# A change to a kernel

A Trainium2 kernel in raw Bass. Each change is traced through the code before it is run; then its result is given, and at the end why.

## The inputs

From the reference program:

~~~python
D_MODEL = 1024
BATCH = 1
SEQ = 128
DEPTH = 1
DEC_BATCH = 1
DEC_SEQ = 256
PAST_LEN = 128
GRID_W = 64
N_HEADS = 8
HEAD_DIM = 64
V_DIM = 2 * HEAD_DIM
AXIS_DIM = HEAD_DIM // 2
ROPE_THETA = 10000.0
N_FOURIER_GROUPS = 4
FOURIER_GROUP = D_MODEL // N_FOURIER_GROUPS
D_FF = 2816
N_EXPERTS = 8
TOP_K = 2
Q_BLOCK = 128
EPS = 1e-6
SUBLN_EPS = 1e-5
N_MOD = 6
LAMBDA_INIT_0 = 0.8 - 0.6 * math.exp(-0.3 * 0)
kernel_name = "hybrid_diffattn_fnet_prefix_diffusion_step"
F32 = jnp.float32
_drawn_inputs = setup_inputs
def setup_inputs(seed: int = 0) -> dict:
    key = jax.random.key(seed)
    ks = iter(jax.random.split(key, 40))
    nrm = lambda shape, s: jax.random.normal(next(ks), shape, F32) * s
    gain = lambda n: 1.0 + 0.02 * jax.random.normal(next(ks), (n,), F32)
    d = D_MODEL
    inv_d = d ** -0.5
    return {
        "x_prompt": nrm((BATCH, SEQ, d), 1.0),
        "x_sample": nrm((DEC_BATCH, DEC_SEQ, d), 1.0),
        "c": nrm((DEC_BATCH, d), 1.0),
        "cache_k_0": nrm((DEC_BATCH, PAST_LEN, N_HEADS, 2 * HEAD_DIM), 1.0),
        "cache_v_0": nrm((DEC_BATCH, PAST_LEN, N_HEADS, V_DIM), 1.0),
        "c_ctx": nrm((d,), 1.0),
        "ada_w_0": nrm((d, N_MOD * d), 0.5 * inv_d),
        "ada_b_0": nrm((N_MOD * d,), 0.02),
        "norm1_g_0": gain(d),
        "norm2_g_0": gain(d),
        "w_qkv_0": nrm((d, 3 * N_HEADS * 2 * HEAD_DIM), inv_d),
        "lambda_q1_0": nrm((HEAD_DIM,), 0.1),
        "lambda_k1_0": nrm((HEAD_DIM,), 0.1),
        "lambda_q2_0": nrm((HEAD_DIM,), 0.1),
        "lambda_k2_0": nrm((HEAD_DIM,), 0.1),
        "subln_g_0": gain(V_DIM),
        "w_o_0": nrm((N_HEADS * V_DIM, d), inv_d),
        "w_gu_0": nrm((d, 2 * D_FF), inv_d),
        "w_down_0": nrm((D_FF, d), D_FF ** -0.5),
        "ada_w_1": nrm((d, N_MOD * d), 0.5 * inv_d),
        "ada_b_1": nrm((N_MOD * d,), 0.02),
        "norm1_g_1": gain(d),
        "norm2_g_1": gain(d),
        "w_fourier_1": nrm((d, d), inv_d),
        "w_router_1": nrm((d, N_EXPERTS), inv_d),
        "w_gu_e_1": nrm((N_EXPERTS, d, 2 * D_FF), inv_d),
        "w_down_e_1": nrm((N_EXPERTS, D_FF, d), D_FF ** -0.5),
        "final_norm_g": gain(d),
    }
def setup_inputs(seed=0):
    import zlib
    import numpy as np
    out = dict(_drawn_inputs(seed))
    spreads = {}
    factors = {'norm1_g_0': 3.117,
     'norm2_g_0': 5.082,
     'lambda_k1_0': 3.571,
     'lambda_q2_0': 3.299,
     'lambda_k2_0': 4.447,
     'subln_g_0': 8.0,
     'norm1_g_1': 52.994,
     'norm2_g_1': 8.987,
     'final_norm_g': 9.599,
     'cache_k_0': 8.0,
     'cache_v_0': 8.0}
    for name, (base, spread) in spreads.items():
        noise = np.random.default_rng([zlib.crc32(name.encode()), seed]).standard_normal(out[name].shape)
        drawn = base * np.exp(spread * noise) if base else spread * noise
        out[name] = __import__('jax').numpy.asarray(drawn.astype(out[name].dtype))
    for name, factor in factors.items():
        out[name] = (out[name] * factor).astype(out[name].dtype)
    return out
~~~

## The kernel

This version passes the check below. Parts that the changes do not touch are left out, as marked.

~~~python
from contextlib import ExitStack
import numpy as np
import concourse.bass as bass
from concourse import mybir
F32 = mybir.dt.float32
F32R = mybir.dt.float32r
I32 = mybir.dt.int32
U32 = mybir.dt.uint32
ALU = mybir.AluOpType
ACT = mybir.ActivationFunctionType
AX = mybir.AxisListType
P = 128
D = 1024
# ... lines 14 to 19 stand in the diff
D_FF = 2816
N_EXP = 8
FFC = D_FF // 256
# ... lines 23 to 25 left out
SCALE = HD ** -0.5
HALF = 512
UNIT = 2048
RAW = 6
RING = 3
def ffn_units():
    out = []
    for c in range(FFC):
        out += [("gu", c, 0), ("gu", c, 1)]
        if c:
            out.append(("down", c - 1, 0))
# ... lines 37 to 61 stand in the diff
SPLIT_AT = [u for u, it in enumerate(STREAM) if it[0] != "ada"]
ADA_AT = [u for u, it in enumerate(STREAM) if it[0] == "ada"]
QKV0, WO0 = 0, len(QKV_UNITS)
FFN0 = WO0 + 4
WF0 = FFN0 + NU
# ... lines 67 to 70 left out
PER_PAIR = 2 * NU
# ... lines 72 to 78 left out
def build(nc, t):
    with ExitStack() as ctx:
        def sb(name, shape, dt=F32, stack=ctx):
            return stack.enter_context(nc.sbuf_tensor(name, shape, dt))
        def sem(name):
            return ctx.enter_context(nc.semaphore(name))
        ps = ctx.enter_context(nc.psum_tensor("ps", [P, 8, HALF], F32))
        raw = sb("raw", [P, RAW, UNIT])
# ... lines 87 to 93 stand in the diff
        tri = sb("tri", [P, P])
        ones = sb("ones", [P, 1])
# ... lines 96 to 100 left out
        modv = sb("modv", [P, 6, 2, KC, 2])
        mod_a = sb("mod_a", [P, 4, KC, 2])
# ... lines 103 to 153 left out
            return (sb("qT", [P, 2, TOK], F32, s), sb("kT", [P, 2, HALF], F32, s),
                    sb("prob", [P, 2, 2, TOK], F32, s), sb("amap", [P, 2, TOK], F32, s),
                    sb("aT", [P, 2, TOK], F32, s))
        h_hi, h_lo = over(phase_h)
        qT, kT, prob, amap, aT = over(phase_attn)
        def dense(s):
            sb("skip_h", [P, 2, KC, TOK], F32, s)
            h32 = sb("h32", [P, KC, TOK], F32, s)
# ... lines 162 to 171 left out
            with ExitStack() as q:
                ff_hi = sb("ff_hi", [P, 2, 2, TOK], F32R, q)
                ff_lo = sb("ff_lo", [P, 2, 2, TOK], F32R, q)
                tnh = sb("tnh", [P, 2, TOK], F32, q)
                hb = sb("hb", [P, 2, TOK], F32, q)
# ... lines 177 to 181 left out
        def one_or_other(s):
            with ExitStack() as q:
                xe = sb("xe", [P, 2, 2, KC, P], F32R, q)
            with ExitStack() as q:
                more = (sb("x_tok", [P, KC, P], F32, q), sb("x_hT", [P, 2, P], F32, q), sb("x_y", [P, D], F32, q))
# ... lines 187 to 199 left out
        qbuf = xn
        obuf = xn
        yacc = xn
        f_cos = xn
        final_g = mrow[:, 0:2, :].rearrange("p a n -> p (a n)")
        raw_loaded = [sem(f"raw_loaded{i}") for i in range(RAW)]
        hi_ready, lo_ready, unit_used, ada_used = map(sem, ("hi_ready", "lo_ready", "unit_used", "ada_used"))
# ... lines 207 to 219 stand in the diff
        o_sq, o_sum, o_ms, o_rs, on_ready = map(sem, ("o_sq", "o_sum", "o_ms", "o_rs", "on_ready"))
        gbc_ps, gbc_sb, proj_acc = map(sem, ("gbc_ps", "gbc_sb", "proj_acc"))
        tanh_ready, ffh_ready, ffhi_ready, fflo_ready, y_ps, y_added = map(
            sem, ("tanh_ready", "ffh_ready", "ffhi_ready", "fflo_ready", "y_ps", "y_added"))
        dft1_ps, dft1_act, dft1_dve, dft2_ps, ft_hi, ft_lo = map(
            sem, ("dft1_ps", "dft1_act", "dft1_dve", "dft2_ps", "ft_hi", "ft_lo"))
        logit_ps, logit_sb, r_neg, r_exp, mask_ready, pos_ps, pos_sb, gate_ready = map(
            sem, ("logit_ps", "logit_sb", "r_neg", "r_exp", "mask_ready", "pos_ps", "pos_sb", "gate_ready"))
        tokT_ps, tok_hi_ready, tok_lo_ready, zeroed = map(sem, ("tokT_ps", "tok_hi_ready", "tok_lo_ready", "zeroed"))
        cols_ready, sel_ready, selT_ps, selT_sb, rows_ps, rows_sb, xe_ps, xe_hi_ready, xe_lo_ready = map(
            sem, ("cols_ready", "sel_ready", "selT_ps", "selT_sb", "rows_ps", "rows_sb", "xe_ps", "xe_hi_ready",
# ... lines 231 to 262 left out
        def nth(i, j, c):
            return 2 * FFC * i + FFC * j + c
# ... lines 265 to 270 stand in the diff
                dst = slot_view(slot, kind)
                if kind == "ada":
# ... lines 273 to 284 left out
            for u, (kind, a, b) in enumerate(STREAM):
                if u >= RAW:
                    before = u - RAW
# ... lines 288 to 334 left out
        def wait_moe_loaded(eng, i, m):
            s = (MOE_U0 + m) % RAW
            more = moe_slot_total[s] * (m // PER_PAIR)
            eng.wait_ge(raw_loaded[s], moe_loaded[m % PER_PAIR] + more + moe_slot_total[s] * i)
        @block.gpsimd
        def _(pool):
            def load_bias(g):
# ... lines 342 to 348 stand in the diff
            load_bias(0)
            for r, name in enumerate(("lambda_q1_0", "lambda_k1_0", "lambda_q2_0", "lambda_k2_0")):
                pool.dma_start(lamv[:, r, :], t[name].partition_broadcast(P)).then_inc(lam_loaded, 16)
# ... lines 352 to 391 left out
            def norm_pool(n):
                for k in range(TILES):
                    pool.wait_ge(ssq_ready, 3 * n + k + 1)
                    pool.tensor_scalar(msq[:, n, k:k + 1], ssq[:, n, k:k + 1], 1.0 / D, EPS,
                                       ALU.mult, ALU.add).then_inc(msq_ready, 1)
                    pool.wait_ge(msq_ready, 3 * n + k + 1)
                    pool.tensor_tensor(rstd[:, n, k:k + 1], msq[:, n, k:k + 1], mhalf[:, 0:1],
                                       ALU.pow).then_inc(rstd_ready, 1)
# ... lines 400 to 410 stand in the diff
            pool.dma_start(iota[:], t["iota"]).then_inc(route_loaded, 16)
# ... lines 412 to 422 stand in the diff
                                   ALU.mult, ALU.add).then_inc(o_ms, 1)
                pool.wait_ge(o_ms, k + 1)
# ... lines 425 to 442 stand in the diff
            act.dma_start(ident[:], t["ident"]).then_inc(ident_loaded, 16)
            row = 0
            for name, n in (("c_ctx", 8), ("c", 8), ("norm1_g_0", 8), ("norm2_g_0", 8),
                            ("norm1_g_1", 8), ("norm2_g_1", 8), ("subln_g_0", 1)):
                src = t[name] if name != "c" else t[name].rearrange("b n -> (b n)")
                act.dma_start(vecs[row:row + n, :], src.rearrange("(k p) -> k p", p=P)).then_inc(vecs_loaded, 16)
# ... lines 449 to 451 left out
            def split_hi(s):
                u = SPLIT_AT[s]
                wait_loaded(act, u)
                if s >= RING:
                    act.wait_ge(unit_used, s - RING + 1)
                act.activation(ring_hi[:, s % RING, :], raw[:, u % RAW, :], ACT.Copy).then_inc(hi_ready, 1)
            def x_ready(n, k):
                if n == 0:
                    act.wait_ge(x_loaded, 32)
                else:
                    act.wait_ge(x_upd, 6 * n - 3 + k + 1)
            def norm_act(n, turned, split, gate_no):
                for k in range(TILES):
                    x_ready(n, k)
                    act.activation(xn[:, k, :], x[:, k, :], ACT.Square,
                                   accum_out=ssq[:, n, k:k + 1]).then_inc(ssq_ready, 1)
# ... lines 468 to 480 stand in the diff
                act.wait_ge(x_upd, 6 * q) if q else act.wait_ge(o_sb, 24)
                for j in range(4):
                    act.wait_ge(gbc_ps, 4 * q + j + 1)
# ... lines 484 to 486 left out
            act.activation(cond_t[:].rearrange("p c k -> p (c k)"), vecsT[:, 0:16], ACT.Tanh,
                           scale=0.5).then_inc(cond_tanh, 1)
# ... lines 489 to 495 stand in the diff
                if s + 2 < len(QKV_UNITS):
                    split_hi(QKV0 + s + 2)
# ... lines 498 to 512 left out
            def exps(i):
                n = P if i % 3 == 0 else TOK
                act.wait_ge(negmax, i + 1)
                if i >= 2:
                    act.wait_ge(a_ready, i - 1)
                for m in range(2):
                    ins = act.activation(prob[:, i % 2, m, 0:n], ps[:, 2 * (i % 2) + m, 0:n], ACT.Exp,
                                         bias=nmx[:, i % 2, m:m + 1], scale=SCALE,
                                         accum_out=sums[:, i % 2, m:m + 1])
                ins.then_inc(exp_done, 1)
            def map_turned(i):
                n = P if i % 3 == 0 else TOK
                act.wait_ge(aT_ps, i + 1)
                if i >= 2:
                    act.wait_ge(o_ps, i - 1)
# ... lines 528 to 556 stand in the diff
                    if c:
                        act.wait_ge(ffh_ready, 2 * c)
                    for j in range(2):
                        act.activation(tnh[:, j, :], ps[:, 2 * j, 0:TOK], ACT.Tanh, scale=0.5).then_inc(tanh_ready, 1)
                    if c >= 2:
                        act.wait_ge(unit_used, FFN0 + FFN_UNITS.index(("down", c - 2, 0)) + 1)
# ... lines 563 to 568 stand in the diff
                act.wait_ge(dft1_ps, n + 1)
# ... lines 570 to 577 stand in the diff
            for s in range(2):
                split_hi(WF0 + s + 2)
# ... lines 580 to 613 left out
            with act.Fori(0, PAIRS) as i:
# ... lines 615 to 620 left out
                for m in range(PER_PAIR + 1):
                    if m:
                        j, (kind, c, kh) = (m - 1) // NU, FFN_UNITS[(m - 1) % NU]
                        if kind == "gu" and kh == 1:
                            act.wait_ge(unit_used, MOE0 + m + PER_PAIR * i)
                            act.activation(et[:, par(j, c), :], ps[:, par(j, c), 0:256], ACT.Tanh,
                                           scale=0.5).then_inc(et_ready, 1)
# ... lines 628 to 679 left out
        def _(dve):
# ... lines 681 to 685 left out
            def split_lo(s):
                u = SPLIT_AT[s]
                dve.wait_ge(hi_ready, s + 1)
                dve.tensor_tensor(ring_lo[:, s % RING, :], raw[:, u % RAW, :],
                                  ring_hi[:, s % RING, :].bitcast(F32), ALU.subtract).then_inc(lo_ready, 1)
# ... lines 691 to 702 left out
            for r in range(2):
                dve.tensor_tensor_reduce(junk[:], lamv[:, 2 * r, :], lamv[:, 2 * r + 1, :], 1.0, 0.0,
                                         ALU.mult, ALU.add, lams[:, r:r + 1]).then_inc(lam_sum, 1)
                dve.wait_ge(lam_sum, r + 1)
            dve.wait_ge(lam_exp, 1)
            link(dve.tensor_scalar(lam[:], lams[:, 2:3], lams[:, 3:4], LAMBDA_INIT, ALU.subtract, ALU.add))
# ... lines 709 to 715 stand in the diff
                for c in range(2):
                    ins = dve.tensor_copy(
                        modv[:, g, :, :, c].rearrange("p v (h q) -> p (v h) q", h=2).rearrange("p j q -> p q j"),
                        src[:, :, :, c])
# ... lines 720 to 726 stand in the diff
                    dve.tensor_tensor(h_lo[:, :, k * P:(k + 1) * P], h32[:, :, k * P:(k + 1) * P],
                                      h_hi[:, :, k * P:(k + 1) * P].bitcast(F32), ALU.subtract).then_inc(hlo_ready, 1)
                return low
            def norm_dve(n, turned, split):
                gs, vs, gc, vc, row = NORMS[n]
                dve.wait_ge(modv_ready, max(gs, gc) + 1)
# ... lines 733 to 735 left out
                ins.then_inc(mod_a_ready, 1)
                dve.wait_ge(mod_a_ready, n + 1)
# ... lines 738 to 746 stand in the diff
                    if k:
                        low(k - 1)
                low(TILES - 1)
            norm_dve(0, 0, 0)
            def rope(n):
                buf = (qbuf, kbuf)[n // 2]
                for k in (1, 2):
# ... lines 754 to 761 left out
                    for f in range(2):
                        for a in range(2):
                            ins = dve.tensor_tensor(halves(g8(rope_b[:]))[:, :, a, f, :], halves(g8(xs))[:, :, a, 1 - f, :],
                                                    halves(table(sin))[:, :, a, f, :], ALU.mult)
# ... lines 766 to 789 stand in the diff
                link(dve.tensor_reduce(mx[:, i % 2, :], ps[:, 2 * (i % 2):2 * (i % 2) + 2, 0:n], AX.X, ALU.max))
                dve.tensor_scalar(nmx[:, i % 2, :], mx[:, i % 2, :], -SCALE, None, ALU.mult).then_inc(negmax, 1)
            def difference(i):
                n = P if i % 3 == 0 else TOK
                dve.wait_ge(exp_done, i + 1)
                link(dve.reciprocal(rs[:, i % 2, :], sums[:, i % 2, :]))
                link(dve.tensor_scalar(l1[:, i % 2:i % 2 + 1], rs[:, i % 2, 1:2], lam[:, 0:1], None, ALU.mult))
                link(dve.tensor_scalar(prob[:, i % 2, 1, 0:n], prob[:, i % 2, 1, 0:n], l1[:, i % 2:i % 2 + 1], None, ALU.mult))
                if i >= 2:
                    dve.wait_ge(aT_ps, i - 1)
                dve.scalar_tensor_tensor(amap[:, i % 2, 0:n], prob[:, i % 2, 0, 0:n], rs[:, i % 2, 0:1],
                                         prob[:, i % 2, 1, 0:n], ALU.mult, ALU.subtract).then_inc(a_ready, 1)
# ... lines 802 to 820 stand in the diff
                                  ALU.add).then_inc(o_sum, 1)
            for k in range(TILES):
                dve.wait_ge(o_rs, k + 1)
                dve.tensor_tensor(obuf[:, k, :].rearrange("p (h d) -> p h d", d=P),
                                  obuf[:, k, :].rearrange("p (h d) -> p h d", d=P),
                                  o_rstd[:, k, :].unsqueeze(2).to_broadcast([P, HEADS, P]),
                                  ALU.mult).then_inc(on_ready, 1)
            low = low_parts(1)
            for k in range(TILES):
                dve.wait_ge(xT_ps, 3 + k + 1)
                dve.wait_ge(o_sum, TILES)
                for q in range(2):
                    ins = dve.tensor_scalar(h32[:, 4 * q:4 * q + 4, k * P:(k + 1) * P],
# ... lines 834 to 841 stand in the diff
                for k in range(TILES):
                    if k < 2:
# ... lines 844 to 848 left out
                    cols = slice(n * HALF, (n + 1) * HALF)
                    link(dve.tensor_tensor(xn[:, k, cols], ps[:, n * 3 + k, :], gbc[:, COND[k], cols], ALU.mult))
                    dve.tensor_tensor(x[:, k, cols], x[:, k, cols], xn[:, k, cols], ALU.add).then_inc(x_upd, 1)
# ... lines 852 to 861 stand in the diff
                    dve.wait_ge(y_ps, 5 * c + n + 1)
                else:
                    dve.wait_ge(unit_used, FFN0 + FFN_UNITS.index(("down", c, 0)) + 1)
                dst = yacc[:, k, half * HALF:(half + 1) * HALF]
                if c == 0:
                    dve.tensor_copy(dst, ps[:, 4 + n % 3, :]).then_inc(y_added, 1)
# ... lines 868 to 882 stand in the diff
                        if c:
                            dve.wait_ge(fflo_ready, 2 * (c - 1) + j + 1)
                        link(dve.scalar_tensor_tensor(hb[:, j, :], tnh[:, j, :], 1.0, ps[:, 2 * j, 0:TOK],
# ... lines 886 to 904 stand in the diff
                for n in range(2):
                    for k in range(TILES):
                        cols = slice(n * HALF, (n + 1) * HALF)
                        link(dve.tensor_tensor(buf[:, k, cols], buf[:, k, cols], gbc[:, COND[k], cols], ALU.mult))
                        dve.tensor_tensor(x[:, k, cols], x[:, k, cols], buf[:, k, cols], ALU.add).then_inc(x_upd, 1)
# ... lines 910 to 977 left out
            for n in range(2 * TILES):
                dve.wait_ge(tok_hi_ready, n + 1)
                cols = slice((n % 2) * HALF, (n % 2 + 1) * HALF)
# ... lines 981 to 985 left out
            def combine(e, k):
                for half in range(2):
                    n = 2 * k + half
                    cols = slice(half * HALF, (half + 1) * HALF)
# ... lines 990 to 1037 left out
            with dve.If(blocks > 0):
                with dve.Fori(0, EXTRA) as b:
# ... lines 1040 to 1055 left out
                    for n in range(6):
                        k, half = n // 2, n % 2
                        cols = slice(half * HALF, (half + 1) * HALF)
# ... lines 1059 to 1071 left out
        def _(pe):
# ... lines 1073 to 1076 left out
            def ada_unit(g, k):
                n = KC * g + k
                u = ADA_AT[n]
                wait_loaded(pe, u)
                if k == 0 and g:
                    pe.wait_ge(modv_ready, g)
                for j in range(4):
                    ins = pe.matmul(ps[32 * j:32 * j + 32, 7, :], cond[:, k, :],
                                    raw[:, u % RAW, j * HALF:(j + 1) * HALF], start=(k == 0), stop=(k == KC - 1))
                ins.then_inc(ada_used, 1)
# ... lines 1087 to 1093 stand in the diff
            pe.transpose(ps[:, 6, 0:49], vecs[:], ident[0:49, 0:49]).then_inc(vecsT_ps, 1)
            pe.wait_ge(cond_ready, 1)
# ... lines 1096 to 1109 stand in the diff
                    for q in range(KC):
                        ins = pe.transpose(ps[:, 2 * k + q // 4, (q % 4) * P:(q % 4 + 1) * P],
                                           xn[:, k, q * P:(q + 1) * P], ident[:])
                    ins.then_inc(xT_ps, 1)
# ... lines 1114 to 1126 stand in the diff
                pe.wait_ge(lo_ready, first + s + 1)
                slot = (first + s) % RING
                for k in range(TILES):
                    if hsem is not None:
                        pe.wait_ge(hsem, hbase + k + 1)
                    for q in range(4):
                        kc = kh * 4 + q
                        cols = slice(k * P, (k + 1) * P)
# ... lines 1135 to 1139 left out
                ins.then_inc(unit_used, 1)
            for s, (_, n, kh) in enumerate(QKV_UNITS):
# ... lines 1142 to 1161 stand in the diff
                h, k = i // 3, i % 3
                pe.wait_ge(qT_sb, h + 1)
                pe.wait_ge(kT_sb, h + 1)
                if i >= 2:
                    pe.wait_ge(exp_done, i - 1)
                keys = slice(0, P) if k == 0 else slice(P, HALF)
                for m in range(2):
                    rows = slice(HD * m, HD * m + HD)
                    ins = pe.matmul(ps[:, 2 * (i % 2) + m, 0:(P if k == 0 else TOK)],
                                    qT[rows, h % 2, k * P:(k + 1) * P], kT[rows, h % 2, keys], start=True, stop=True)
                ins.then_inc(score_ps, 1)
            def turn_map(i):
                pe.wait_ge(a_ready, i + 1)
                if i:
                    pe.wait_ge(aT_sb, i)
                for b in range(1 if i % 3 == 0 else 3):
                    ins = pe.transpose(ps[:, 4, b * P:(b + 1) * P], amap[:, i % 2, b * P:(b + 1) * P], ident[:])
                ins.then_inc(aT_ps, 1)
            def values(i):
                h, k = i // 3, i % 3
                cols = slice(h * P, (h + 1) * P)
# ... lines 1183 to 1202 stand in the diff
            def projection(first, w, hsem, hbase):
                for s in range(4):
                    n, kh = s // 2, s % 2
                    project(first, n, kh, s, 3 * n, proj_acc, 4 * w + 2 * n, hsem if s == 0 else None, hbase)
            pe.wait_ge(h32_ready, 6)
# ... lines 1208 to 1210 left out
            pe.wait_ge(hlo_ready, 9)
            for s, (kind, c, kh) in enumerate(FFN_UNITS):
                pe.wait_ge(lo_ready, FFN0 + s + 1)
                slot = (FFN0 + s) % RING
                if kind == "gu":
                    if kh == 0 and c:
                        pe.wait_ge(ffh_ready, 2 * c)
                    for q in range(4):
                        for b in range(4):
                            w = q * HALF + (b % 2) * 256 + (b // 2) * P
                            cols = slice(w, w + P)
# ... lines 1222 to 1224 left out
                else:
# ... lines 1226 to 1228 left out
                    for n in range(6):
# ... lines 1230 to 1232 left out
                        for j in range(2):
                            cols = slice(k * P, (k + 1) * P)
                            w = slice(j * D + half * HALF, j * D + (half + 1) * HALF)
                            ins = mm3(ps[:, 4 + n % 3, :], ff_hi[:, c % 2, j, cols], ff_lo[:, c % 2, j, cols],
                                      ring_hi[:, slot, w], ring_lo[:, slot, w], j == 0, j == 1)
# ... lines 1238 to 1248 stand in the diff
                if n >= 6:
                    pe.wait_ge(dft1_act if n % 2 == 0 else dft1_dve, (n - 6) // 2 + 1)
# ... lines 1251 to 1256 left out
            for q in range(KC):
                cols = slice(q * P, (q + 1) * P)
# ... lines 1259 to 1267 left out
            pe.wait_ge(ft_lo, KC)
            projection(WF0, 1, None, 0)
# ... lines 1270 to 1275 stand in the diff
                for q in range(KC):
                    ins = pe.matmul(ps[:, 6, k * N_EXP:(k + 1) * N_EXP], h32[:, q, k * P:(k + 1) * P], wr[:, q, :],
# ... lines 1278 to 1441 left out
def shape_constants():
    f = np.float32
    rows = 256 // 64
    row = np.repeat(np.arange(rows), 64).astype(f)
# ... lines 1446 to 1450 left out
    def wave(n):
        a = 2 * np.pi * (np.outer(np.arange(n), np.arange(n)) % n) / n
        return np.cos(a), np.sin(a)
    c256, s256 = wave(256)
# ... lines 1455 to 1460 stand in the diff
        "rope_sin": (np.sin(ang) * sign).astype(f),
        "dft_ch": (np.concatenate([c256, s256], axis=1) / 16).astype(f),
# ... lines 1463 to 1480 left out
~~~

## The check

Each version is built for the chip and then run in the instruction-level simulator with its race detector on. The run must end, and the outputs must be finite and agree with the reference within bounds. A version can fail by a data race, a semaphore race, a deadlock, NaN or inf, wrong values, a read of memory that it has not written, or a refusal by the build. The simulator fills memory that was never written with NaN and refuses most reads of bytes that still belong to an earlier tile. The race detector takes semaphore waits and drains, with what follows from them, as order. Queue order serves between TensorE's matmuls and transposes, except in the row-tile case below; on another engine it does not order a compute instruction's write after an earlier compute instruction's read, whatever the distance. It also counts as data races, when nothing orders them, two engines on one PSUM bank and 32-partition quadrant, reads included; two matmuls from different row tiles of one tiling mode into one bank and quadrant; and two Pool instructions in which different Q7 cores both read or both write the same 16 partitions, the cores being counted from each operand's start partition. A wait on an engine's compute instruction covers its earlier compute instructions. Most reads of SBUF or PSUM bytes last written under another tensor's name are refused, padding included.

## Change 1, to the kernel above

~~~diff
--- before.py
+++ after.py
@@ -14,6 +14,7 @@
 KC = D // P
 TILES = 3
 TOK = TILES * P
+GATE_GROUPS = (1, 2, 4, 5)
 COND = (0, 1, 1)
 HEADS = 8
 HD = 64
@@ -37,25 +38,20 @@
     return out + [("down", FFC - 1, 0)]
 FFN_UNITS = ffn_units()
 NU = len(FFN_UNITS)
-def ada_slots(steps, groups, double):
-    todo = [(g, k) for g in groups for k in range(KC)]
-    out = []
-    for s in range(steps):
-        n = 2 if s < double else 1
-        out.append(todo[:n])
-        todo = todo[n:]
-    assert not todo
-    return out
 QKV_UNITS = [("qkv", n, kh) for n in range(6) for kh in range(2)]
-QKV_ADA = ada_slots(len(QKV_UNITS), (1, 2), 4)
-FFN_ADA = ada_slots(NU, (3, 4, 5), 0)
+ITEMS = HEADS * TILES
+def ada_at(item):
+    n = 2 * (item - 1)
+    return [(1 + m // KC, m % KC) for m in (n, n + 1)] if 0 <= n < 5 * KC else []
+def ada_complete(item):
+    before = ada_at(item - 1)
+    return before[1][0] if before and before[1][1] == KC - 1 else None
 def stream_before_experts():
     s = [("ada", 0, k) for k in range(KC)]
-    for u, more in zip(QKV_UNITS, QKV_ADA):
-        s += [u] + [("ada", g, k) for g, k in more]
+    s += QKV_UNITS
+    s += [("ada", g, k) for g in range(1, 6) for k in range(KC)]
     s += [("wo", n, kh) for n in range(2) for kh in range(2)]
-    for u, more in zip(FFN_UNITS, FFN_ADA):
-        s += [(u[0], u[1], u[2])] + [("ada", g, k) for g, k in more]
+    s += FFN_UNITS
     s += [("wf", n, kh) for n in range(2) for kh in range(2)]
     return s
 STREAM = stream_before_experts()
@@ -87,7 +83,9 @@
         ring_hi = sb("ring_hi", [P, RING, UNIT], F32R)
         ring_lo = sb("ring_lo", [P, RING, UNIT], F32R)
         x = sb("x", [P, TILES, D])
-        mrow = sb("mrow", [P, 3, HALF])
+        mrow = sb("mrow", [P, 2, HALF])
+        gates = sb("gates", [P, HALF])
+        lane = sb("lane", [P, 6])
         gbc = sb("gbc", [P, 2, D])
         ident = sb("ident", [P, P])
         iota = sb("iota", [P, P])
@@ -207,13 +205,14 @@
         x_loaded, vecs_loaded, ident_loaded, lam_loaded = map(sem, ("x_loaded", "vecs_loaded", "ident_loaded", "lam_loaded"))
         rope_loaded, cache_loaded, dft_loaded, route_loaded, final_g_loaded = map(
             sem, ("rope_loaded", "cache_loaded", "dft_loaded", "route_loaded", "final_g_loaded"))
+        lane_loaded, gates_ready = map(sem, ("lane_loaded", "gates_ready"))
         bias_loaded = [sem(f"bias_loaded{g}") for g in range(6)]
         const_ready, vecsT_ps, vecsT_sb, cond_tanh, cond_ready, vch, lam_exp, lam_sum = map(
             sem, ("const_ready", "vecsT_ps", "vecsT_sb", "cond_tanh", "cond_ready", "vch", "lam_exp", "lam_sum"))
         mrow_ready, modT_ps, modv_ready, mod_a_ready = map(
             sem, ("mrow_ready", "modT_ps", "modv_ready", "mod_a_ready"))
-        ssq_ready, msq_ready, rstd_ready, xn_ready, xT_ps, h32_ready, hhi_ready, hlo_ready, x_upd = map(
-            sem, ("ssq_ready", "msq_ready", "rstd_ready", "xn_ready", "xT_ps", "h32_ready", "hhi_ready", "hlo_ready", "x_upd"))
+        ssq_ready, msq_ready, rstd_ready, xn_ready, xT_ps, h32_ready, h32_upper, hhi_ready, hlo_ready, x_upd = map(
+            sem, ("ssq_ready", "msq_ready", "rstd_ready", "xn_ready", "xT_ps", "h32_ready", "h32_upper", "hhi_ready", "hlo_ready", "x_upd"))
         qkv_acc, qkv_sb, rope_done, ctx_stored = map(sem, ("qkv_acc", "qkv_sb", "rope_done", "ctx_stored"))
         qkT_ps, qT_sb, kT_sb, score_ps, negmax, exp_done, a_ready, aT_ps, aT_sb, o_ps, o_sb = map(
             sem, ("qkT_ps", "qT_sb", "kT_sb", "score_ps", "negmax", "exp_done", "a_ready", "aT_ps", "aT_sb", "o_ps", "o_sb"))
@@ -265,6 +264,7 @@
         def down_used(i, j, c):
             jj, cc = (j, c - 2) if c >= 2 else (j - 1, c - 2 + FFC)
             return MOE0 + NU * jj + FFN_UNITS.index(("down", cc, 0)) + 1 + PER_PAIR * i
+        NORMS = ((0, 0, 0, 1, 16), (1, 1, 2, 0, 24), (3, 0, 3, 1, 32), (4, 1, 5, 0, 40))
         @block.sync
         def _(sp):
             def load(slot, kind, a, b, source=None, loaded=raw_loaded):
@@ -342,7 +342,7 @@
                 b = t[f"ada_b_{g // 3}"]
                 for j in range(4):
                     src = b[(g % 3) * UNIT + j * HALF:(g % 3) * UNIT + (j + 1) * HALF]
-                    pool.dma_start(mrow[32 * j:32 * j + 32, g % 3, :],
+                    pool.dma_start(mrow[32 * j:32 * j + 32, g % 2, :],
                                    src.partition_broadcast(32)).then_inc(bias_loaded[g], 16)
             pool.memset(mhalf[:], -0.5).then_inc(const_ready, 1)
             pool.memset(ones[:], 1.0).then_inc(const_ready, 1)
@@ -400,11 +400,11 @@
             pool.wait_ge(const_ready, 2)
             norm_pool(0)
             load_bias(1)
-            load_bias(2)
             for c, name in enumerate(("rope_cos", "rope_sin")):
                 pool.dma_start((cos, sin)[c][:], t[name].rearrange("(t p) n -> p t n", p=P)).then_inc(rope_loaded, 16)
             for c, name in enumerate(("cache_k_0", "cache_v_0")):
                 pool.dma_start(gbc[:, c, :], t[name].rearrange("b p h d -> (b p) (h d)")).then_inc(cache_loaded, 16)
+            pool.dma_start(lane[:], t["lane"]).then_inc(lane_loaded, 16)
             pool.dma_start(dft_ch[:], t["dft_ch"].rearrange("(k p) n -> p k n", p=P)).then_inc(dft_loaded, 16)
             pool.dma_start(dft_p[:], t["dft_p"].rearrange("p (k n) -> p k n", k=2)).then_inc(dft_loaded, 16)
             pool.dma_start(dft_s[:], t["dft_s"].rearrange("(k p) (c n) -> p k c n", p=P, c=2)).then_inc(dft_loaded, 16)
@@ -412,11 +412,14 @@
             pool.dma_start(tri[:], t["tri"]).then_inc(route_loaded, 16)
             pool.dma_start(wr[:], t["w_router_1"].rearrange("(k p) n -> p k n", p=P)).then_inc(route_loaded, 16)
             pool.wait_ge(modv_ready, 1)
-            load_bias(3)
+            load_bias(2)
             pool.wait_ge(qkv_sb, 3 * 3 + 1)
             pool.dma_start(t["k_ctx"], kbuf[:, 0, :]).then_inc(ctx_stored, 16)
             pool.wait_ge(qkv_sb, 3 * 5 + 1)
             pool.dma_start(t["v_ctx"], v[:, 0, :]).then_inc(ctx_stored, 16)
+            for g in range(3, 6):
+                pool.wait_ge(modv_ready, g - 1)
+                load_bias(g)
             for k in range(TILES):
                 pool.wait_ge(o_sum, k + 1)
                 pool.tensor_scalar(o_msq[:, k, :], o_ssq[:, k, :], 1.0 / P, SUBLN_EPS,
@@ -425,18 +428,14 @@
                 pool.tensor_tensor(o_rstd[:, k, :], o_msq[:, k, :], mhalf[:, 0:HEADS],
                                    ALU.pow).then_inc(o_rs, 1)
             norm_pool(1)
-            pool.wait_ge(gbc_ps, 4)
-            load_bias(4)
-            pool.wait_ge(gbc_ps, 8)
-            load_bias(5)
+            pool.wait_ge(modv_ready, 6)
+            pool.dma_start(final_g, t["final_norm_g"].partition_broadcast(P)).then_inc(final_g_loaded, 16)
             norm_pool(2)
             norm_pool(3)
             pool.wait_ge(tokT_ps, 2 * TILES)
             for buf in (acc[:], y_hi[:].bitcast(F32), y_lo[:].bitcast(F32), selT[:, 1, :].bitcast(F32), gate_col[:]):
                 pool.memset(buf, 0.0).then_inc(zeroed, 1)
             further_blocks()
-            pool.wait_ge(gbc_ps, 16)
-            pool.dma_start(final_g, t["final_norm_g"].partition_broadcast(P)).then_inc(final_g_loaded, 16)
             norm_pool(4)
         @block.scalar
         def _(act):
@@ -468,13 +467,27 @@
                 for k in range(TILES):
                     act.wait_ge(rstd_ready, 3 * n + k + 1)
                     act.activation(xn[:, k, :], x[:, k, :], ACT.Copy, scale=rstd[:, n, k:k + 1]).then_inc(xn_ready, 1)
+                modulate(n, turned)
                 if gate_no is not None:
                     spread_gate(gate_no)
                 if split is not None:
-                    high_parts(turned, split)
-            def high_parts(turned, split):
+                    high_parts(turned, split, n)
+            def modulate(n, turned):
+                gs, vs = NORMS[n][0:2]
+                act.wait_ge(mod_a_ready, n + 1)
+                for k in range(TILES):
+                    act.wait_ge(xT_ps, 3 * turned + k + 1)
+                    for q in range(4, KC):
+                        ins = act.activation(h32[:, q, k * P:(k + 1) * P],
+                                             ps[:, 2 * k + 1, (q - 4) * P:(q - 3) * P], ACT.Identity,
+                                             scale=mod_a[:, n, q, COND[k]:COND[k] + 1],
+                                             bias=modv[:, gs, vs, q, COND[k]:COND[k] + 1])
+                    ins.then_inc(h32_upper, 1)
+            def high_parts(turned, split, norm_no):
                 for k in range(TILES):
                     act.wait_ge(h32_ready, 3 * turned + k + 1)
+                    if norm_no is not None:
+                        act.wait_ge(h32_upper, 3 * norm_no + k + 1)
                     act.activation(h_hi[:, :, k * P:(k + 1) * P], h32[:, :, k * P:(k + 1) * P],
                                    ACT.Copy).then_inc(hhi_ready, 1)
             def spread_gate(q):
@@ -489,7 +502,7 @@
             act.wait_ge(lam_sum, 2)
             act.activation(lams[:, 2:4], lams[:, 0:2], ACT.Exp).then_inc(lam_exp, 1)
             norm_act(0, 0, None, None)
-            high_parts(0, 0)
+            high_parts(0, 0, 0)
             split_hi(QKV0)
             split_hi(QKV0 + 1)
             for s in range(len(QKV_UNITS) + 1):
@@ -528,29 +541,26 @@
                 act.activation(aT[:, i % 2, 0:n], ps[:, 4, 0:n], ACT.Copy).then_inc(aT_sb, 1)
             keys_turned(0)
             exps(0)
-            for i in range(24):
+            for i in range(ITEMS + 1):
+                if 1 <= i:
+                    map_turned(i - 1)
+                if i + 1 < ITEMS:
+                    exps(i + 1)
                 if i % 3 == 1 and i // 3 + 1 < HEADS:
                     keys_turned(i // 3 + 1)
-                if i + 1 < 24:
-                    exps(i + 1)
-                map_turned(i)
+                if ITEMS - 2 <= i < ITEMS:
+                    split_hi(WO0 + i - (ITEMS - 2))
             act.wait_ge(ctx_stored, 32)
             for k in range(TILES):
                 act.wait_ge(o_sb, 24)
                 act.activation(kbuf[:, k, :], obuf[:, k, :], ACT.Square).then_inc(o_sq, 1)
-            split_hi(WO0)
-            split_hi(WO0 + 1)
             spread_gate(0)
-            high_parts(1, 1)
-            for s in range(2):
-                split_hi(WO0 + s + 2)
+            high_parts(1, 1, None)
+            for s in range(WO0 + 2, FFN0 + 2):
+                split_hi(s)
             norm_act(1, 2, None, 1)
-            high_parts(2, 2)
-            split_hi(FFN0)
-            split_hi(FFN0 + 1)
+            high_parts(2, 2, 1)
             for s in range(NU + 1):
-                if s + 2 < NU:
-                    split_hi(FFN0 + s + 2)
                 if s and FFN_UNITS[s - 1][0] == "gu" and FFN_UNITS[s - 1][2] == 1:
                     c = FFN_UNITS[s - 1][1]
                     act.wait_ge(unit_used, FFN0 + s)
@@ -563,6 +573,10 @@
                     for j in range(2):
                         act.wait_ge(ffh_ready, 2 * c + j + 1)
                         act.activation(ff_hi[:, c % 2, j, :], hb[:, j, :], ACT.Copy).then_inc(ffhi_ready, 1)
+                if s + 2 < NU:
+                    split_hi(FFN0 + s + 2)
+            split_hi(WF0)
+            split_hi(WF0 + 1)
             norm_act(2, 3, None, 2)
             for n in range(0, 12, 2):
                 k, g = n // 4, n % 4
@@ -570,8 +584,6 @@
                 act.wait_ge(xT_ps, 3 * 3 + 3)
                 act.activation(f_cos[:, k, g * 256:(g + 1) * 256], ps[:, n % 6, 0:256], ACT.Copy)
                 act.activation(f_sin[:, k, g * 256:(g + 1) * 256], ps[:, n % 6, 256:512], ACT.Copy).then_inc(dft1_act, 1)
-            split_hi(WF0)
-            split_hi(WF0 + 1)
             for k in range(KC):
                 act.wait_ge(dft2_ps, k + 1)
                 act.activation(h_hi[:, k, :], ps[:, k % 6, 0:TOK], ACT.Copy).then_inc(ft_hi, 1)
@@ -709,7 +721,18 @@
             def ada_rows_out(g):
                 dve.wait_ge(ada_used, KC * (g + 1))
                 dve.wait_ge(bias_loaded[g], 64)
-                dve.tensor_tensor(mrow[:, g % 3, :], ps[:, 7, :], mrow[:, g % 3, :], ALU.add).then_inc(mrow_ready, 1)
+                dve.tensor_tensor(mrow[:, g % 2, :], ps[:, 7, :], mrow[:, g % 2, :], ALU.add).then_inc(mrow_ready, 1)
+                if g in GATE_GROUPS:
+                    n = GATE_GROUPS.index(g)
+                    dve.wait_ge(mrow_ready, g + 1)
+                    if n == 0:
+                        dve.wait_ge(lane_loaded, 16)
+                        ins = dve.tensor_scalar(gates[:], mrow[:, g % 2, :], lane[:, g:g + 1], None, ALU.mult)
+                    else:
+                        dve.wait_ge(gates_ready, n)
+                        ins = dve.scalar_tensor_tensor(gates[:], mrow[:, g % 2, :], lane[:, g:g + 1], gates[:],
+                                                       ALU.mult, ALU.add)
+                    ins.then_inc(gates_ready, 1)
             def ada_cols_out(g):
                 dve.wait_ge(modT_ps, g + 1)
                 src = ps[:, 7, :].rearrange("p (q j r) -> p q j r", q=4, j=4)
@@ -720,7 +743,6 @@
                 ins.then_inc(modv_ready, 1)
             ada_rows_out(0)
             ada_cols_out(0)
-            NORMS = ((0, 0, 0, 1, 16), (1, 1, 2, 0, 24), (3, 0, 3, 1, 32), (4, 1, 5, 0, 40))
             def low_parts(split):
                 def low(k):
                     dve.wait_ge(hhi_ready, 3 * split + k + 1)
@@ -738,9 +760,9 @@
                 low = low_parts(split) if split is not None else (lambda k: None)
                 for k in range(TILES):
                     dve.wait_ge(xT_ps, 3 * turned + k + 1)
-                    for q in range(KC):
+                    for q in range(4):
                         ins = dve.tensor_scalar(h32[:, q, k * P:(k + 1) * P],
-                                                ps[:, 2 * k + q // 4, (q % 4) * P:(q % 4 + 1) * P],
+                                                ps[:, 2 * k, q * P:(q + 1) * P],
                                                 mod_a[:, n, q, COND[k]:COND[k] + 1],
                                                 modv[:, gs, vs, q, COND[k]:COND[k] + 1], ALU.mult, ALU.add)
                     ins.then_inc(h32_ready, 1)
@@ -766,24 +788,18 @@
                     link(ins)
                     dve.tensor_tensor(xs, rope_a[:], rope_b[:], ALU.add).then_inc(rope_done, 1)
                     dve.wait_ge(rope_done, 2 * n + k)
-            def ada_events(plan, step):
-                return [g for s, more in enumerate(plan) if s == step for g, k in more if k == KC - 1]
             split_lo(QKV0)
             split_lo(QKV0 + 1)
             for s in range(len(QKV_UNITS) + 2):
-                for g in ada_events(QKV_ADA, s - 2):
-                    ada_cols_out(g)
                 if s + 2 < len(QKV_UNITS):
                     split_lo(QKV0 + s + 2)
                 if 2 <= s < 10 and s % 2 == 0:
                     rope(s // 2 - 1)
-                for g in ada_events(QKV_ADA, s - 1):
-                    ada_rows_out(g)
             def queries_turned(h):
                 dve.wait_ge(qkT_ps, h + 1)
                 if h >= 2:
                     dve.wait_ge(score_ps, 3 * (h - 1))
-                dve.tensor_copy(qT[:, h % 2, :], ps[:, 7, 0:TOK]).then_inc(qT_sb, 1)
+                dve.tensor_copy(qT[:, h % 2, :], ps[:, 5, 0:TOK]).then_inc(qT_sb, 1)
             def row_max(i):
                 n = P if i % 3 == 0 else TOK
                 dve.wait_ge(score_ps, i + 1)
@@ -802,19 +818,25 @@
             def out_rows(i):
                 h, k = i // 3, i % 3
                 dve.wait_ge(o_ps, i + 1)
-                dve.tensor_copy(obuf[:, k, h * P:(h + 1) * P], ps[:, 5, k * P:(k + 1) * P]).then_inc(o_sb, 1)
+                dve.tensor_copy(obuf[:, k, h * P:(h + 1) * P], ps[:, 5, TOK:HALF]).then_inc(o_sb, 1)
             queries_turned(0)
             row_max(0)
-            for i in range(24):
+            for i in range(ITEMS + 3):
+                if i < ITEMS:
+                    difference(i)
+                if i >= 3:
+                    out_rows(i - 3)
+                if i + 1 < ITEMS:
+                    row_max(i + 1)
+                group = ada_complete(i)
+                if group is not None:
+                    ada_rows_out(group)
                 if i % 3 == 1 and i // 3 + 1 < HEADS:
                     queries_turned(i // 3 + 1)
-                if i + 1 < 24:
-                    row_max(i + 1)
-                difference(i)
-                if i:
-                    out_rows(i - 1)
-            out_rows(23)
-            split_lo_wo = [WO0, WO0 + 1]
+                if group is not None:
+                    ada_cols_out(group)
+                if ITEMS - 2 <= i < ITEMS:
+                    split_lo(WO0 + i - (ITEMS - 2))
             for k in range(TILES):
                 dve.wait_ge(o_sq, k + 1)
                 dve.tensor_reduce(o_ssq[:, k, :], kbuf[:, k, :].rearrange("p (h d) -> p h d", d=P), AX.X,
@@ -834,8 +856,6 @@
                                             ps[:, 2 * k + q, :].rearrange("p (q n) -> p q n", q=4),
                                             sub_g[:, 0:1], None, ALU.mult)
                 ins.then_inc(h32_ready, 1)
-            for s in split_lo_wo:
-                split_lo(s)
             for k in range(TILES):
                 low(k)
             def add_projection(w, n, first):
@@ -852,10 +872,15 @@
             split_lo(WO0 + 2)
             split_lo(WO0 + 3)
             add_projection(0, 0, WO0)
+            split_lo(FFN0)
+            split_lo(FFN0 + 1)
             add_projection(0, 1, WO0)
             norm_dve(1, 2, 2)
-            split_lo(FFN0)
-            split_lo(FFN0 + 1)
+            def low_hidden(c):
+                for j in range(2):
+                    dve.wait_ge(ffhi_ready, 2 * c + j + 1)
+                    dve.tensor_tensor(ff_lo[:, c % 2, j, :], hb[:, j, :], ff_hi[:, c % 2, j, :].bitcast(F32),
+                                      ALU.subtract).then_inc(fflo_ready, 1)
             def add_y(c, n):
                 k, half = n // 2, n % 2
                 if n < 5:
@@ -868,15 +893,9 @@
                 else:
                     dve.wait_ge(y_added, 6 * (c - 1) + n + 1)
                     dve.tensor_tensor(dst, ps[:, 4 + n % 3, :], dst, ALU.add).then_inc(y_added, 1)
-            for s in range(NU + 2):
-                for g in ada_events(FFN_ADA, s - 2):
-                    ada_cols_out(g)
-                if s + 2 < NU:
-                    split_lo(FFN0 + s + 2)
-                prev = FFN_UNITS[s - 1] if 1 <= s <= NU else None
-                down = s < NU and FFN_UNITS[s][0] == "down"
-                silu = prev is not None and prev[0] == "gu" and prev[2] == 1
-                if silu:
+            for s in range(NU + 1):
+                prev = FFN_UNITS[s - 1] if s else None
+                if prev is not None and prev[0] == "gu" and prev[2] == 1:
                     c = prev[1]
                     for j in range(2):
                         dve.wait_ge(tanh_ready, 2 * c + j + 1)
@@ -886,19 +905,16 @@
                                                       ALU.add, ALU.mult))
                         dve.scalar_tensor_tensor(hb[:, j, :], hb[:, j, :], 0.5, ps[:, 2 * j + 1, 0:TOK],
                                                  ALU.mult, ALU.mult).then_inc(ffh_ready, 1)
-                if down:
-                    for n in range(3):
-                        add_y(FFN_UNITS[s][1], n)
-                if silu:
-                    for j in range(2):
-                        dve.wait_ge(ffhi_ready, 2 * c + j + 1)
-                        dve.tensor_tensor(ff_lo[:, c % 2, j, :], hb[:, j, :], ff_hi[:, c % 2, j, :].bitcast(F32),
-                                          ALU.subtract).then_inc(fflo_ready, 1)
-                if down:
-                    for n in range(3, 6):
-                        add_y(FFN_UNITS[s][1], n)
-                for g in ada_events(FFN_ADA, s - 1):
-                    ada_rows_out(g)
+                    for n in range(6 if c else 0):
+                        if n == 3:
+                            low_hidden(c)
+                        add_y(c - 1, n)
+                    if c == 0:
+                        low_hidden(c)
+                if s + 2 < NU:
+                    split_lo(FFN0 + s + 2)
+            for n in range(6):
+                add_y(FFC - 1, n)
             dve.wait_ge(y_added, 6 * FFC)
             dve.wait_ge(gbc_sb, 8)
             def add_gated(buf):
@@ -1087,7 +1103,7 @@
             def ada_turn(g):
                 pe.wait_ge(mrow_ready, g + 1)
                 for q in range(4):
-                    ins = pe.transpose(ps[:, 7, q * P:(q + 1) * P], mrow[:, g % 3, q * P:(q + 1) * P], ident[:])
+                    ins = pe.transpose(ps[:, 7, q * P:(q + 1) * P], mrow[:, g % 2, q * P:(q + 1) * P], ident[:])
                 ins.then_inc(modT_ps, 1)
             pe.wait_ge(ident_loaded, 16)
             pe.wait_ge(vecs_loaded, 7 * 16)
@@ -1096,14 +1112,6 @@
             for k in range(KC):
                 ada_unit(0, k)
             ada_turn(0)
-            def ada_step(plan, s):
-                if 1 <= s <= len(plan):
-                    for g, k in plan[s - 1]:
-                        if k == KC - 1:
-                            ada_turn(g)
-                if s < len(plan):
-                    for g, k in plan[s]:
-                        ada_unit(g, k)
             def turn_rows(ordinal, ready, base):
                 for k in range(TILES):
                     pe.wait_ge(ready, base + k + 1)
@@ -1114,13 +1122,13 @@
             def spread_gate(q):
                 layer, second = q // 2, q % 2
                 g = 3 * layer + 1 + second
-                pe.wait_ge(mrow_ready, g + 1)
+                pe.wait_ge(gates_ready, GATE_GROUPS.index(g) + 1)
                 for n in range(4):
                     if n or q:
                         pe.wait_ge(gbc_sb, 4 * q + n)
                     c, half = n // 2, n % 2
-                    row = 32 * (2 * second + half) + c
-                    pe.matmul(ps[:, 6, :], ident[:, row:row + 1].to_broadcast([P, P]), mrow[:, g % 3, :],
+                    row = 32 * (2 * second + half) + 2 * g + c
+                    pe.matmul(ps[:, 6, :], ident[:, row:row + 1].to_broadcast([P, P]), gates[:],
                               start=True, stop=True).then_inc(gbc_ps, 1)
             turn_rows(0, xn_ready, 0)
             def project(first, n, kh, s, banks, acc_sem, acc_base, hsem, hbase):
@@ -1142,20 +1150,19 @@
                 if kh == 0 and n >= 2:
                     pe.wait_ge(qkv_sb, 3 * (n - 1))
                 project(QKV0, n, kh, s, (n % 2) * 3, qkv_acc, 2 * n, hlo_ready if s == 0 else None, 0)
-                ada_step(QKV_ADA, s)
-            ada_step(QKV_ADA, len(QKV_UNITS))
             def turn_heads(h):
                 if h:
                     pe.wait_ge(qT_sb, h)
                     pe.wait_ge(kT_sb, h)
                 else:
-                    pe.wait_ge(modv_ready, 3)
                     pe.wait_ge(qkv_sb, 18)
                     pe.wait_ge(rope_done, 8)
                     pe.wait_ge(cache_loaded, 32)
+                if h > 1:
+                    pe.wait_ge(o_sb, 3 * h - 4)
                 cols = slice(h * P, (h + 1) * P)
                 for k in range(TILES):
-                    pe.transpose(ps[:, 7, k * P:(k + 1) * P], qbuf[:, k, cols], ident[:])
+                    pe.transpose(ps[:, 5, k * P:(k + 1) * P], qbuf[:, k, cols], ident[:])
                     pe.transpose(ps[:, 6, k * P:(k + 1) * P], kbuf[:, k, cols], ident[:])
                 pe.transpose(ps[:, 6, TOK:HALF], gbc[:, 0, cols], ident[:]).then_inc(qkT_ps, 1)
             def scores(i):
@@ -1183,20 +1190,27 @@
                 pe.wait_ge(aT_sb, i + 1)
                 if i:
                     pe.wait_ge(o_sb, i)
+                pe.wait_ge(qT_sb, min((i + 4) // 3, HEADS - 1) + 1)
                 vs = [v[:, 0, cols]] if k == 0 else [v[:, 1, cols], v[:, 2, cols], gbc[:, 1, cols]]
                 for b, vb in enumerate(vs):
-                    ins = pe.matmul(ps[:, 5, k * P:(k + 1) * P], aT[:, i % 2, b * P:(b + 1) * P], vb,
+                    ins = pe.matmul(ps[:, 5, TOK:HALF], aT[:, i % 2, b * P:(b + 1) * P], vb,
                                     start=(b == 0), stop=(b == len(vs) - 1))
                 ins.then_inc(o_ps, 1)
             turn_heads(0)
             scores(0)
-            for i in range(24):
+            for i in range(ITEMS + 2):
+                if i + 1 < ITEMS:
+                    scores(i + 1)
+                if 1 <= i <= ITEMS:
+                    turn_map(i - 1)
+                if ada_complete(i) is not None:
+                    ada_turn(ada_complete(i))
                 if i % 3 == 1 and i // 3 + 1 < HEADS:
                     turn_heads(i // 3 + 1)
-                if i + 1 < 24:
-                    scores(i + 1)
-                turn_map(i)
-                values(i)
+                for g, k in ada_at(i):
+                    ada_unit(g, k)
+                if i >= 2:
+                    values(i - 2)
             pe.wait_ge(o_sb, 24)
             turn_rows(1, on_ready, 0)
             spread_gate(0)
@@ -1238,11 +1252,10 @@
                         if n < 5:
                             ins.then_inc(y_ps, 1)
                 ins.then_inc(unit_used, 1)
-                ada_step(FFN_ADA, s)
-            ada_step(FFN_ADA, NU)
             turn_rows(3, xn_ready, 6)
             spread_gate(2)
             pe.wait_ge(h32_ready, 12)
+            pe.wait_ge(h32_upper, 9)
             pe.wait_ge(dft_loaded, 48)
             for n in range(12):
                 k, g = n // 4, n % 4
@@ -1270,6 +1283,7 @@
             turn_rows(4, xn_ready, 9)
             spread_gate(3)
             pe.wait_ge(h32_ready, 15)
+            pe.wait_ge(h32_upper, 12)
             pe.wait_ge(gbc_sb, 16)
             pe.wait_ge(route_loaded, 48)
             for k in range(TILES):
@@ -1455,6 +1469,7 @@
     c128, s128 = wave(128)
     return {
         "ident": np.eye(128, dtype=f),
+        "lane": (np.arange(128)[:, None] % 32 // 2 == np.arange(6)[None, :]).astype(f),
         "iota": np.tile(np.arange(128, dtype=f), (128, 1)),
         "tri": np.triu(np.ones((128, 128), f), 1),
         "rope_cos": np.cos(ang).astype(f),
~~~

### Trace

1. Hunks in order.
- `GATE_GROUPS = (1, 2, 4, 5)`; `ada_at` and `ada_complete` replace `ada_slots`; ada groups 1 to 5 move in STREAM between the QKV and wo units.
- `mrow` shrinks to 2 rows; new `gates`, `lane`; new semaphores `lane_loaded`, `gates_ready`, `h32_upper`; `NORMS` moves up.
- Pool: bias slot `g % 2`, biases 2 to 5 gated by `modv_ready`, `lane` load, earlier `final_g` load.
- ACT: `modulate` writes `h32[:, 4:8]` from banks 1, 3, 5; attention loop reordered; `split_hi` calls move.
- DVE: `gates` accumulation; `h32[:, 0:4]` from banks 0, 2, 4; `qT` read from bank 5; `out_rows` from `ps[:, 5, TOK:HALF]`; attention and FFN loops reordered.
- PE: `spread_gate` reads `gates`; q transposes and values share bank 5; ada units enter the attention loop; `h32_upper` waits.
- Host constant `lane`.

2. Ada plan. `ada_at(1)` is (1,0),(1,1); `ada_at(4)` is (1,6),(1,7); `ada_at(20)` is (5,6),(5,7); item 21 gives n=40, empty. `ada_complete` yields groups 1 to 5 at items 5, 9, 13, 17, 21. PE runs `ada_turn(g)` ahead of `ada_unit(g+1, 0)`, which waits `modv_ready >= g+1`, raised by `ada_cols_out(g)` after `modT_ps`. Bank 7 alternates cleanly between PE and DVE.

3. `mrow` slots. `load_bias(2)` into row 0 follows `modv_ready >= 1`, which follows `ada_turn(0)`. `load_bias(3)` into row 1 waits `modv_ready >= 2`: `ada_cols_out(1)` comes after the `gates` op of group 1 on DVE, and a wait covers earlier instructions. `final_g` spans rows 0:2 and waits `modv_ready >= 6`; `spread_gate` no longer reads `mrow`. The Pool waits at `qkv_sb` precede these and are met before attention. Closed.

4. `gates`. First write is a full `tensor_scalar` at g=1 after `mrow_ready >= 2` and `lane_loaded`. Later groups wait `gates_ready >= n`. Lane g selects partitions with `p % 32 // 2 == g`, rows 2g and 2g+1 of each quadrant; `row = 32*(2*second+half) + 2*g + c` lands there. This needs `cond` column r to hold condition r % 2; the lines building `cond` are left out. PE's `spread_gate(0)` waits only `gates_ready >= 1`, but `pe.wait_ge(o_sb, 24)` comes first, and `out_rows(23)` at i=26 follows the last `gates` write at i=21. No race.

5. `modulate` banks. ACT reads bank 2k+1, DVE bank 2k, both after `xT_ps`. In `norm_act`, `modulate` precedes `spread_gate`; PE `spread_gate` uses bank 6. `mod_a_ready >= n+1` needs only `modv_ready`, so no cycle. PE reuse of banks 1, 3, 5: norm 0 and 1 via `hlo_ready`, `hhi_ready`, `h32_upper`; norm 2 via `h32_upper >= 9`; norm 3 via `h32_upper >= 12`. The counts 3, 6, 9, 12 fit n=0 to 3. With a split, `high_parts(turned, split, n)` waits `h32_upper`. Does the ACT write of `h32` follow older readers? For norm 1 these are ACT `high_parts(1,1)` and DVE `low(k)`; `xT_ps` follows `xn_ready`, `x_upd`, which is later on DVE than `low`, and `low` waited `hhi_ready`. Ordered.

6. Bank 5, PE writes against DVE reads. PE order per trip i: `scores(i+1)`, `turn_map(i-1)`, `ada_turn`, `turn_heads`, ada units, `values(i-2)`. `turn_heads(h)` runs at i=3h-2; the values issued so far are 0 to 3h-5. It waits `o_sb >= 3h-4`, meaning `out_rows(3h-5)` is done, and `qT_sb >= h`. For h=1, i=1, no values exist yet. `values(j)` runs at i=j+2 and waits `o_sb >= j` and `qT_sb >= min((j+4)//3, 7)+1`. Heads turned by trip j+2: h with 3h-2 <= j+2, h = (j+4)//3. So j=0 waits 2 (heads 0, 1), j=2 waits 3, j=17 waits 8, j=23 waits 8. Every DVE read of bank 5 precedes the next PE write. `out_rows(j)` waits `o_ps >= j+1`, and the next PE write waits `o_sb`. `queries_turned(h)` waits `qkT_ps`, after earlier values. The transposes clear written-bits between groups only, and each values group opens with `start=True`.

7. Cycle test at h=2, i=4. PE `turn_heads(2)` needs `out_rows(1)`, on DVE at i=4 after `difference(4)`. That needs `exps(4)` (ACT i=3, after `map_turned(2)`, needing `turn_map(2)` at PE i=3 and `o_ps >= 1` from `values(0)` at PE i=2) and `aT_ps >= 3`. `out_rows(1)` needs `values(1)` at PE i=3, which needs `o_sb >= 1` from DVE i=3, `aT_sb >= 2`, `qT_sb >= 2`. All earlier. DVE then runs `row_max(5)`, needing `scores(5)`, first on PE i=4, needing `exp_done >= 4`. Then `queries_turned(2)` after `turn_heads(2)`; it needs `score_ps >= 3`. No cycle.

8. Cycle test with `map_turned`. `map_turned(i)` waits `o_ps >= i-1`, `values(i-2)`, at the end of PE trip i. `turn_map(i+1)` at PE trip i+2 waits `aT_sb >= i+1`. `values(j)` waits `aT_sb >= j+1`, from ACT trip j+1, whose earlier work `keys_turned` at trip j needs `turn_heads` at PE trip j. `values(j)` waits `o_sb >= j`: `out_rows(j-1)` at DVE trip j+2 after `difference(j+2)`, needing `exps(j+2)` at ACT trip j+1 and `row_max(j+2)`, `scores(j+2)` at PE trip j+1. Free.

9. Ada at i=13 (group 3, also `i % 3 == 1`). DVE: `difference(13)`, `out_rows(10)`, `row_max(14)`, `ada_rows_out(3)`, `queries_turned(5)`, `ada_cols_out(3)`. PE: `scores(14)`, `turn_map(12)`, `ada_turn(3)`, `turn_heads(5)` (needs `o_sb >= 11`, given), `ada_unit(4,0)`. The orders match. `bias_loaded[3]` needs `modv_ready >= 2`, given at i=5.

10. Score buffers. `exps(i)` writes `prob` after `a_ready >= i-1`; `nmx[i % 2]` is rewritten by `row_max(i+2)` after `difference(i+1)` and `score_ps`, behind `exp_done`. `rs` and `l1` are rewritten in `difference(i+2)` after `exp_done >= i+3`, whose `exps` waited `a_ready >= i+1`. `mx` rewriting follows `negmax` through `exps` and `scores`. Ordered.

11. Early wo splits. `split_hi(12)` at ACT i=22 waits `unit_used >= 10`, met, and for raw unit 8+12+40=60, whose slot frees with ada unit 54, used by PE trip 18. `split_lo` at DVE i=22, 23 follows. `split_hi(WO0+2 .. FFN0+1)` = 14 to 17 wait `unit_used` 12, 13, 14, 15; 15 needs wo step 2, which needs `lo_ready >= 15`, `split_lo(14)`. DVE does 14, 15, `add_projection(0,0)`, then `split_lo(16)`, `split_lo(17)`. Wo steps use banks 0-2 and 3-5, and `gbc_sb` comes from `spread_gate(0)`, ahead on ACT. No cycle. The SP reuse waits are left out.

12. FFN. Units: gu0a, gu0b, gu1a, gu1b, down0, gu2a. At s=4 (c=1) DVE does silu(1), `add_y(0, 0..2)`, `low_hidden(1)`, `add_y(0, 3..5)`, then `split_lo(FFN0+6)`. PE down0 is unit 4, whose low was split at s=2. ACT at s=4 does tanh(1), `ff_hi`, then `split_hi(FFN0+6)`, waiting unit 3. For c=2, `ff_hi` waits down0 used. `ff_lo` follows `ffhi_ready`. The last unit down10 needs `low_hidden(10)`, done at s=31; the trailing `add_y(10, n)` brings `y_added` to 66. `split_hi(WF0)` with WF0=49 waits `unit_used >= 47`, then 48, both met before down10 ends. `split_lo(WF0)` on DVE is left out.

13. Bank 6 and space. The dropped `modv_ready >= 3` guarded bank 7, which `turn_heads` no longer writes. `mrow` loses 2 KiB, `gates` adds 2 KiB, `lane` 24 bytes. `t["lane"]` comes from `shape_constants`; its wiring is left out. ACT `Identity` with pointer scale and bias from SBUF on a PSUM source is legal.

14. Weighing. No printed line shows a fault. The riskiest new access is the shared bank 5, closed by `pe.wait_ge(o_sb, 3 * h - 4)` and the `qT_sb` wait in `values`. The remaining risk lies in unprinted waits and tight space. The forecast is a pass.

Verdict before the run: it passes the check (chance of passing: 66 in 100).

### Result

The version passed the check.

## Why change 1 passed

A near version failed with a data race:

~~~text
PsumBankConflict: PSUM bank conflict (core 0): DVE READ(ps) and the earlier PE WRITE(ps) both use PSUM bank 5, partitions 0-31, and nothing orders them: the earlier instruction is PE instruction #563 and engine DVE is only synchronized with PE instructions through #558.
Prior Instruction I-6027 :  PE Matmult out=[dt.float32@ps_set+2816:[[4096, 128], [1, 128]]] in=[dt.float32@ident_set:[[128, 128], [1, 128]], dt.float32@xn_set+2304:[[3072, 128], [1, 128]]] start_tensor_calc=True stop_tensor_calc=True is_transpose=True tile_size=(128, 128) tile_position=(0, 0) 
[cut]
~~~

From that version to this one:

~~~diff
--- before.py
+++ after.py
@@ -822,7 +822,9 @@
             queries_turned(0)
             row_max(0)
-            for i in range(ITEMS + 2):
+            for i in range(ITEMS + 3):
                 if i < ITEMS:
                     difference(i)
+                if i >= 3:
+                    out_rows(i - 3)
                 if i + 1 < ITEMS:
                     row_max(i + 1)
@@ -830,10 +832,8 @@
                 if group is not None:
                     ada_rows_out(group)
-                if i >= 2:
-                    out_rows(i - 2)
+                if i % 3 == 1 and i // 3 + 1 < HEADS:
+                    queries_turned(i // 3 + 1)
                 if group is not None:
                     ada_cols_out(group)
-                if i % 3 == 1 and i // 3 + 1 < HEADS:
-                    queries_turned(i // 3 + 1)
                 if ITEMS - 2 <= i < ITEMS:
                     split_lo(WO0 + i - (ITEMS - 2))
@@ -1159,4 +1159,6 @@
                     pe.wait_ge(rope_done, 8)
                     pe.wait_ge(cache_loaded, 32)
+                if h > 1:
+                    pe.wait_ge(o_sb, 3 * h - 4)
                 cols = slice(h * P, (h + 1) * P)
                 for k in range(TILES):
@@ -1189,4 +1191,5 @@
                 if i:
                     pe.wait_ge(o_sb, i)
+                pe.wait_ge(qT_sb, min((i + 4) // 3, HEADS - 1) + 1)
                 vs = [v[:, 0, cols]] if k == 0 else [v[:, 1, cols], v[:, 2, cols], gbc[:, 1, cols]]
                 for b, vb in enumerate(vs):
@@ -1203,10 +1206,10 @@
                 if ada_complete(i) is not None:
                     ada_turn(ada_complete(i))
-                if i >= 2:
-                    values(i - 2)
                 if i % 3 == 1 and i // 3 + 1 < HEADS:
                     turn_heads(i // 3 + 1)
                 for g, k in ada_at(i):
                     ada_unit(g, k)
+                if i >= 2:
+                    values(i - 2)
             pe.wait_ge(o_sb, 24)
             turn_rows(1, on_ready, 0)
~~~

Bank 5 is the weak place. Before the change the q transposes went to `ps[:, 7, ...]`, so within the attention loop only `values` and `out_rows` used bank 5. Now `turn_heads` writes `ps[:, 5, k * P:(k + 1) * P]` and `out_rows` reads `ps[:, 5, TOK:HALF]`. The columns are disjoint, but the Trainium skill, page "PSUM — Partial Sum Buffer", states that two engines on one bank and quadrant collide at any address. The message agrees.

I-6027 writes `ps_set+2816` (5·512 + 256, so k=2) from `xn_set+2304` (2·1024 + 2·128), which is `turn_heads(2)` at i=4. In the near version `values(2)` came just before it. The DVE read is likely `out_rows(2)`, which waits only `o_ps >= 3`. The gap from #558 to #563 fits, since that transpose is the fifth of the group.

Here `values(i - 2)` ends the trip, so values 0 to 3h-5 precede `turn_heads(h)`. `pe.wait_ge(o_sb, 3 * h - 4)` holds the transposes until `out_rows(3h-5)` has finished; for h=2 that count is 2. `out_rows(i - 3)` supplies the count ahead of `queries_turned`, so no cycle forms. `out_rows(2)` now waits on a `values(2)` issued after the transposes.

The `qT_sb` wait in `values` closes the other pair, a values write against `queries_turned`. Omitting that wait alone was not run.

On a chip. No chip run of this version is shown, and a pass in the simulator leaves that open.

The trace in hindsight. Step 6 decided it, and its numbers recount correctly: 3h-5, 3h-4, and `qT_sb` waits of 2, 3, 8, 8. Steps 7 to 9 ruled out a cycle.

One statement is false. Step 3 says "The Pool waits at `qkv_sb` precede these", but `load_bias(2)` comes before those waits; only biases 3 to 5 and `final_g` follow them. The verdict is unaffected.

Left-out lines carried step 4 (`cond` layout), step 5 ("needs only `modv_ready`" and the norm 3 call), step 11 (SP reuse waits), step 12 (`split_lo(WF0)`) and step 13 (`lane` wiring). The pass settles these, and the space doubt, for the build and the simulator.

To carry over. When a change puts a second result into spare columns of a PSUM bank that another engine already reads, list every PE write and every read of that bank in loop order. Check that each PE write waits for the last earlier read and each read waits on the latest write, whatever the columns.
